# Rescheduling in the fused trunk: timed background steps, input norm of the first token block, attention operand prefetch and score column cuts

A Trainium2 kernel in Tile, reviewed for correctness before it was run.

## The reference

~~~python
import math
import jax, jax.numpy as jnp
from jax import lax
import numpy as np
D_MODEL = 1024
BATCH = 1
SEQ = 2048
DEPTH = 1
N_HEADS = 16
HEAD_DIM = D_MODEL // N_HEADS
N_MIXERS = 2
CHUNK = 64
LEFT_CHUNKS = 8
BAND = (LEFT_CHUNKS + 1) * CHUNK
REL_CLIP = 128
N_REL = (CHUNK - 1) + REL_CLIP + 1
Q_BLOCK = 128
D_FF = int(math.ceil(D_MODEL * 8 / 3 / 256) * 256)
N_A_LAYERS = (DEPTH + N_MIXERS - 1) // N_MIXERS
RMS_EPS = 1e-6
kernel_name = "hybrid_chunkattn_stickbreak_trunk"
def rms_norm(x, g):
    xf = x.astype(jnp.float32)
    y = xf * lax.rsqrt(jnp.mean(xf * xf, axis=-1, keepdims=True) + RMS_EPS)
    return (y * g.astype(jnp.float32)).astype(x.dtype)
def split_heads(h, w_qkv):
    b, s, _ = h.shape
    qkv = (h @ w_qkv).reshape(b, s, 3, N_HEADS, HEAD_DIM)
    qkv = jnp.transpose(qkv, (2, 0, 3, 1, 4))
    return qkv[0], qkv[1], qkv[2]
def merge_heads(o):
    b, h, s, d = o.shape
    return jnp.transpose(o, (0, 2, 1, 3)).reshape(b, s, h * d)
def chunk_relpos_attention(h, w_qkv, w_o, rel_bias):
    b, s, _ = h.shape
    n_chunks = s // CHUNK
    q, k, v = split_heads(h, w_qkv)
    i_idx = np.arange(CHUNK)[:, None]
    j_idx = np.arange(BAND)[None, :]
    rel = np.clip(LEFT_CHUNKS * CHUNK + i_idx - j_idx, -(CHUNK - 1), REL_CLIP) + (CHUNK - 1)
    bias = jnp.take(rel_bias, jnp.asarray(rel, dtype=jnp.int32), axis=1).astype(jnp.float32)
    scale = 1.0 / math.sqrt(HEAD_DIM)
    outs = []
    for c in range(n_chunks):
        k0 = max(0, (c - LEFT_CHUNKS) * CHUNK)
        k1 = (c + 1) * CHUNK
        n_keys = k1 - k0
        q_blk = q[:, :, c * CHUNK:(c + 1) * CHUNK]
        sc = jnp.einsum('bhqd,bhkd->bhqk', q_blk, k[:, :, k0:k1]).astype(jnp.float32) * scale
        sc = sc + bias[None, :, :, BAND - n_keys:]
        p = jax.nn.softmax(sc, axis=-1).astype(v.dtype)
        outs.append(jnp.einsum('bhqk,bhkd->bhqd', p, v[:, :, k0:k1]))
    o = jnp.concatenate(outs, axis=2)
    return merge_heads(o) @ w_o
def stick_breaking_attention(h, w_qkv, w_o):
    b, s, _ = h.shape
    q, k, v = split_heads(h, w_qkv)
    scale = 1.0 / math.sqrt(HEAD_DIM)
    outs = []
    for qb in range(s // Q_BLOCK):
        n_keys = (qb + 1) * Q_BLOCK
        q_blk = q[:, :, qb * Q_BLOCK:(qb + 1) * Q_BLOCK]
        z = jnp.einsum('bhqd,bhkd->bhqk', q_blk, k[:, :, :n_keys]).astype(jnp.float32) * scale
        t_pos = qb * Q_BLOCK + np.arange(Q_BLOCK)
        causal = jnp.asarray((np.arange(n_keys)[None, :] < t_pos[:, None])[None, None])
        log_keep = jnp.where(causal, jax.nn.log_sigmoid(-z), 0.0)
        suffix = lax.cumsum(log_keep, axis=3, reverse=True) - log_keep
        a = jnp.where(causal, jnp.exp(jax.nn.log_sigmoid(z) + suffix), 0.0).astype(v.dtype)
        outs.append(jnp.einsum('bhqk,bhkd->bhqd', a, v[:, :, :n_keys]))
    o = jnp.concatenate(outs, axis=2)
    return merge_heads(o) @ w_o
def swiglu(h, w_gate, w_up, w_down):
    return (jax.nn.silu(h @ w_gate) * (h @ w_up)) @ w_down
def setup_inputs(seed: int = 0) -> dict:
    key = jax.random.key(seed)
    ks = jax.random.split(key, 12)
    d, f = D_MODEL, D_FF
    nrm = lambda k, shape, fan: jax.random.normal(k, shape, jnp.float32) * (fan ** -0.5)
    gain = lambda k: 1.0 + 0.02 * jax.random.normal(k, (DEPTH, d), jnp.float32)
    return {
        "x": jax.random.normal(ks[0], (BATCH, SEQ, d), jnp.float32),
        "g_pre_mix": gain(ks[1]),
        "g_post_mix": gain(ks[2]),
        "w_qkv": nrm(ks[3], (DEPTH, d, 3 * d), d),
        "w_o": nrm(ks[4], (DEPTH, d, d), d),
        "rel_bias": 0.5 * jax.random.normal(ks[5], (N_A_LAYERS, N_HEADS, N_REL), jnp.float32),
        "g_pre_ffn": gain(ks[6]),
        "g_post_ffn": gain(ks[7]),
        "w_gate": nrm(ks[8], (DEPTH, d, f), d),
        "w_up": nrm(ks[9], (DEPTH, d, f), d),
        "w_down": nrm(ks[10], (DEPTH, f, d), f),
    }
def reference(x, g_pre_mix, g_post_mix, w_qkv, w_o, rel_bias, g_pre_ffn, g_post_ffn, w_gate, w_up, w_down):
    for i in range(DEPTH):
        h = rms_norm(x, g_pre_mix[i])
        if i % N_MIXERS == 0:
            m = chunk_relpos_attention(h, w_qkv[i], w_o[i], rel_bias[i // N_MIXERS])
        else:
            m = stick_breaking_attention(h, w_qkv[i], w_o[i])
        x = x + rms_norm(m, g_post_mix[i])
        h = rms_norm(x, g_pre_ffn[i])
        x = x + rms_norm(swiglu(h, w_gate[i], w_up[i], w_down[i]), g_post_ffn[i])
    return x
_drawn_inputs = setup_inputs
def setup_inputs(seed=0):
    import zlib
    import numpy as np
    out = dict(_drawn_inputs(seed))
    spreads = {}
    factors = {'g_post_mix': 3.414, 'g_pre_ffn': 3.305, 'g_post_ffn': 4.957}
    for name, (base, spread) in spreads.items():
        noise = np.random.default_rng([zlib.crc32(name.encode()), seed]).standard_normal(out[name].shape)
        drawn = base * np.exp(spread * noise) if base else spread * noise
        out[name] = __import__('jax').numpy.asarray(drawn.astype(out[name].dtype))
    for name, factor in factors.items():
        out[name] = (out[name] * factor).astype(out[name].dtype)
    return out
~~~

## The kernel before

This version passed the check below.

Parts that the change does not touch are left out, as marked.

~~~python
from collections import deque
from contextlib import ExitStack
import concourse.bass as bass
import concourse.tile as tile
from concourse import mybir
from concourse._compat import with_exitstack
from concourse.masks import make_identity
F32 = mybir.dt.float32
F32R = mybir.dt.float32r
I32 = mybir.dt.int32
AF = mybir.ActivationFunctionType
ALU = mybir.AluOpType
PSUM = bass.MemoryType.PSUM
DRAM = bass.MemoryType.DRAM
P = 128
D = 1024
SEQ = 2048
NH = 16
NPAIR = NH // 2
DFF = 2816
KT = D // P
HALF = 512
GROUP = 2 * HALF
NG = SEQ // GROUP
NQ = SEQ // HALF
NF = DFF // P
LEFT = 4
N_REL = 192
EXT = 768
EPS = 1e-6
GUESS = 0x5F3759DF - 0x00400000
BIG = 1.0e38
BLOCKS = ("B11", "B21", "T1", "T2", "B22", "T3", "T4")
FACTOR = {"B11": "A11", "B21": "A12", "T1": "S1", "T2": "S2", "B22": "S4", "T3": "S3", "T4": "A22"}
BLOCK_AT = {"A11": 0, "A21": 1, "A22": 2, "A12": 3}
# ... lines 36 to 50 left out
):
# ... lines 52 to 58 left out
    const = ctx.enter_context(tc.tile_pool(name="const", bufs=1))
    dram = ctx.enter_context(tc.tile_pool(name="dram", bufs=1, space=DRAM))
    wp = ctx.enter_context(tc.tile_pool(name="wp", bufs=2))
    hp = ctx.enter_context(tc.tile_pool(name="hp", bufs=2))
    xp = ctx.enter_context(tc.tile_pool(name="xp", bufs=2))
    ps = ctx.enter_context(tc.tile_pool(name="ps", bufs=2, space=PSUM))
    ident = const.tile([P, P], F32, name="ident")
    make_identity(nc, ident)
    neg_half = const.tile([P, 1], F32, name="neg_half")
    dve.memset(neg_half, -0.5)
    ones = const.tile([P, 1], F32, name="ones")
    dve.memset(ones, 1.0)
    gt = const.tile([P, 4, KT], F32, name="gt")
    sp.dma_start(gt, gains)
    PRE_MIX, POST_MIX, PRE_FFN, POST_FFN = range(4)
    x1_d = [dram.tile([P, KT, HALF], F32, name=f"x1_{i}") for i in range(2 * NG)]
    q_d = [[dram.tile([P, 2, HALF], F32, name=f"q_{p}_{n}") for p in range(NPAIR)] for n in range(NQ)]
    k_d = [[dram.tile([P, 2, HALF], F32, name=f"k_{p}_{n}") for p in range(NPAIR)] for n in range(NQ)]
    v_d = [dram.tile([P, 4, D], F32, name=f"v_{n}") for n in range(NQ)]
    o_d = [dram.tile([P, KT, HALF], F32, name=f"o_{n}") for n in range(NQ)]
    y_d = [dram.tile([P, KT, HALF], F32, name=f"y_{i}") for i in range(2)]
    a_d = [{n: dram.tile([P, NF // 2, HALF], F32, name=f"a{n}_{g}") for n in BLOCKS} for g in range(NG)]
    sum_d = {n: dram.tile([NF // 2, P, HALF], F32, name=f"d_{n}") for n in ("S1", "S2", "S3", "S4")}
    n_ht = [0]
    ext_d = dram.tile([NH, EXT], F32, name="ext_d")
    def bias_rows():
        ext = phase["fp"].tile([P, 1024], F32, tag="w4", name="ext", bufs=phase["w4"])[0:NH, 0:EXT]
# ... lines 86 to 99 left out
    def w_tile(name):
        t = wp.tile([P, 2, 1024], F32R, tag="w", name=f"w_{name}", bufs=4)
# ... lines 102 to 106 left out
    def fetch():
# ... lines 108 to 111 left out
        for c in range(2):
            here = slice(c * 1024, c * 1024 + 1024)
            if "fp" in phase:
                part = phase["fp"].tile([P, 1024], F32, tag="w4", name=f"raw_{n}_{c}", bufs=phase["w4"])
            else:
                part = phase["ap"].tile([P, 1024], F32, tag="raw", name=f"raw_{n}_{c}", bufs=2)
# ... lines 118 to 148 left out
    def dense_bank(n):
        if "psf" in phase and n % 2:
            return bank("mm")
        return ps.tile([P, HALF], F32, tag="mm", name="mm")
# ... lines 153 to 166 left out
    def drain():
        while later:
            later.popleft()[1]()
    def behind(w, n, lag, load, use):
        def one(k):
            def go():
                if k < n:
                    load(k)
# ... lines 175 to 177 left out
        return [one(k) for k in range(n + lag)]
    def pause(w):
        return [(w, lambda: None)]
    turn = [0]
    def scratch(name):
        n = turn[0] % (4 + phase.get("tmp", 0))
        turn[0] += 1
        if n >= 4:
            return phase["fp"].tile([P, HALF], F32, tag="tmp", name=name, bufs=phase["tmp"])
        return xp.tile([P, HALF], F32, tag="sc", name=name, bufs=4)
    def narrow(name):
        return scratch(name)[:, :HALF]
    def io(name):
        return xp.tile([P, HALF], F32, tag="io", name=name, bufs=3)
    def row_tile(tag, name):
        return phase["fp" if "fp" in phase else "ap"].tile([P, HALF], F32, tag=tag, name=name, bufs=1)
    def nrm_tile(name):
        return row_tile("nrm", name)
    def add_square(src, total, first, eng=dve, sq=None):
        if first:
            act.activation(total, src, AF.Square)
# ... lines 199 to 203 left out
    def rstd_steps(total, dst, wait=8.0, keep=None, bank=None, extra=None, then=None):
# ... lines 205 to 207 left out
        def by_token():
# ... lines 209 to 216 left out
            m = const.tile([P, 4], F32, tag="ms", name="ms", bufs=2)
            dve.tensor_scalar(m[:, :nb], pt[:, 0, :nb], 1.0 / D, EPS, op0=ALU.mult, op1=ALU.add)
            r[0] = const.tile([P, 4], F32, tag="rs", name="rs", bufs=2) if keep is None else keep
            pool.tensor_tensor(r[0][:, :nb], m[:, :nb], neg_half.to_broadcast([P, nb]), op=ALU.pow)
        def back():
            if then is None:
                spread(r[0], dst, bank)
            else:
                then(transposed(r[0], nb, bank))
        return [(1.0, by_token)] + pause(wait) + [(1.0, back)]
    def root_steps(total, w):
        t = {}
# ... lines 229 to 243 left out
        def square():
            dve.tensor_tensor(t["a"], t["y"], t["y"], op=ALU.mult)
        def scaled():
            dve.scalar_tensor_tensor(t["a"], t["a"], -1.0, total, op0=ALU.mult, op1=ALU.mult)
        def better(out):
# ... lines 249 to 253 left out
    def norm_bank(name):
        return ps.tile([P, 4, P], F32, tag="mm", name=name)
# ... lines 256 to 265 left out
    def hb_tile(n, dtype=F32R, shape=(2, 4, HALF)):
        n_ht[0] += 1
        pool_ = hp if n < 4 else phase["fp"]
        return pool_.tile([P, *shape], dtype, tag=f"hb{n}", name=f"hb{n}_{n_ht[0]}", bufs=1)
# ... lines 270 to 276 left out
    class Post:
        def __init__(self, y, total, gain, res, dst):
            self.y, self.total, self.gain, self.res, self.dst = y, total, gain, res, dst
        def finish(self, w, share):
            def one(dt):
                def go():
                    y, io = self.y[dt], self.res[:, dt, :]
                    dve.scalar_tensor_tensor(
# ... lines 285 to 292 left out
    SEQ_OF = (1, 0, 2, 3)
# ... lines 294 to 297 left out
    def bias_tile(n, h, t=None):
        fresh = t is not None or len(bias_bufs) < 4
        if t is None:
            if fresh:
                bias_bufs.append(phase["ap"].tile([P, 640], F32, name=f"bias{h}", bufs=1))
# ... lines 303 to 333 left out
    def first_banks():
        ring[:] = [phase["psa"].tile([P, HALF], F32, name=f"tt{n}", bufs=1) for n in range(2)]
        st_of[:] = [phase["pss"].tile([P, 2 * HALF], F32, name=f"st{h}", bufs=1) for h in range(2)]
    def later_banks():
        stack_s.close()
        phase["pss"] = stack_s.enter_context(tc.tile_pool(name="pss1", bufs=2, space=PSUM, reuse_waits="tile"))
        st_of[:] = [phase["pss"].tile([P, 3 * HALF], F32, name="st", bufs=1)] * 2
        ring.append(phase["pss"].tile([P, HALF], F32, name="tt2", bufs=1))
    class Attend:
# ... lines 343 to 348 left out
        def bank(self, name):
            if self.alone and name != "t5":
                return ps.tile([P, HALF], F32, tag="mm", name="tt")
# ... lines 352 to 355 left out
        def load(self, begin=False):
# ... lines 357 to 361 left out
            else:
                self.q = ap.tile([P, 4, HALF], F32R, tag="q", name=f"q_{n}_{p}", bufs=2)
                self.kk = ap.tile([P, 2, 2 * HALF], F32R, tag="k", name=f"k_{n}_{p}", bufs=2)
# ... lines 365 to 373 left out
            else:
                self.bias = [bias_tile(2 * jobs.index(self) + h, 2 * p + h) for h in range(2)]
            if p % 2 == 0:
                here = slice(p * P, p * P + 256)
                if begin:
                    v = rest[:, 0].rearrange("d a c -> d (a c)").rearrange("d (b c) -> d b c", b=8)
                else:
                    v = ap.tile([P, 8, 256], F32, tag="v", name=f"v_{n}_{p}", bufs=2)
# ... lines 382 to 388 left out
            return [(r, 4 - ib + r if r <= ib else r - 1 - ib) for r in range(5)]
        def scores(self, ib):
            ap = phase["ap"]
            q, kk = self.q, self.kk
            cols = slice(ib * P, ib * P + P)
            if self.prev:
                n, k0 = 640, ib * P
                cuts = [(P, 512, 768), (768, 1024, 1408)]
            else:
                n, k0 = (ib + 1) * P, HALF
                cuts = [(0, n), (512, 512 + n)]
            if self.alone:
                cuts = [(0, 512, 640)] * 2
            for h in range(2):
                c0, st = cuts[h][0], st_of[h]
                for a, b in zip(cuts[h][:-1], cuts[h][1:]):
                    key = slice(k0 + a - c0, k0 + b - c0)
                    pe.matmul(st[:, a:b], q[:, 2 * h, cols], kk[:, h, key], start=True, stop=False)
                    pe.matmul(st[:, a:b], q[:, 2 * h + 1, cols], kk[:, h, key], start=False, stop=True)
            rows = ap.tile([P, 8], F32, tag="rows", name="rows", bufs=4)
            for h in range(2):
                c0, st = cuts[h][0], st_of[h]
                sc = ap.tile([P, 640], F32, tag="sc", name="sc", bufs=8)
                nmax = rows[:, 4 + h : 5 + h]
                t = self.bias[h]
# ... lines 414 to 422 left out
            self.open = (ib, rows, n)
        def scaled(self):
            ib, rows, n = self.open
            dve.reciprocal(rows[:, 2:4], rows[:, 0:2])
# ... lines 427 to 431 left out
        def transposed(self, ib):
            if self.pT is None:
                t = xp.tile([P, 10 * HALF], F32, tag="big", name="pT", bufs=1)
# ... lines 435 to 438 left out
            for h in range(2):
                part = blocks[:4]
                tt = self.bank("tt").rearrange("p (a b) -> p a b", a=4)
                for u, (r, b) in enumerate(part):
                    pe.transpose(tt[:, u, :], sc[h][:, b * P : b * P + P], ident)
                dst = self.pT[:, h, 0 : len(part), cols]
                if h == 0:
                    dve.tensor_copy(dst, tt[:, : len(part), :])
                else:
                    act.activation(dst, tt[:, : len(part), :], AF.Copy)
            self.rest = (sc, blocks[4], cols) if self.prev else None
        def fifth(self):
# ... lines 451 to 457 left out
        def output(self):
# ... lines 459 to 467 left out
            for m, (r, kb, c0, c1) in enumerate(terms):
                for h in range(2):
                    c = (p % 2) * P + h * 64
                    pe.matmul(
                        po[heads[h], c0:c1], v[:, kb, c : c + 64], self.pT[:, h, r, c0:c1],
                        start=m == 0, stop=m == len(terms) - 1,
                    )
            if p == 0:
# ... lines 476 to 478 left out
    def o_quarter(n):
        src = ats[n]
        last = n == SEQ_OF[-1]
        osums[n] = row_tile("osum", f"osum_{n}") if SEQ_OF.index(n) % 2 else const.tile([P, HALF], F32, name=f"osum_{n}", tag="osum", bufs=1)
        for d2 in range(KT // 2):
            w = take()
            if last and d2 == KT // 2 - 1:
                back.ahead(-2)
            for dt in (2 * d2, 2 * d2 + 1):
                pt = dense_bank(dt)
                c = slice((dt % 2) * P, (dt % 2) * P + P)
                for k in range(KT):
                    products(pt, w.hi(k, c), w.lo(k, c), src.hi(k), src.lo(k), k == 0, k == KT - 1)
                    yield 3 * C512
                    if k == 3 and len(ready) == taken[0] and dt % 2:
                        part_split(0)
                    elif k == KT - 2 and dt % 2 and len(ready) > taken[0]:
                        part_split(1)
                t = io("y")
                act.activation(t, pt, AF.Copy)
                sp.dma_start(o_d[n][:, dt, :], t)
                add_square(pt, osums[n], dt == 0)
    class Blocks:
        def __init__(self, src, gain, slots):
            self.src, self.gain = src, gain
            self.slot = dict(zip(("B21", "B22", "T3", "T4", "B11", "T1", "T2"), slots))
            self.r = [const.tile([P, 4], F32, tag="hr", name="hr", bufs=8) for _ in range(2)]
            self.t, self.raw, self.done = {}, {}, set()
        def sums(self, w, on_all=False):
            steps = []
            if on_all:
                self.rows = []
            for t in range(2):
                c = {}
                def load(k, t=t, c=c):
                    c[k] = io("sum")
                    sp.dma_start(c[k], self.src[t][:, k, :])
                def use(k, c=c):
                    if k == 0 and on_all:
                        self.total = phase["fp"].tile([P, HALF], F32, tag="tot", name="row", bufs=2)
                        self.rows.append(self.total)
                    elif k == 0:
                        self.total = nrm_tile("total")
                    add_square(c.pop(k), self.total, k == 0)
                steps += behind(w, KT, 2, load, use)
                if on_all:
                    steps.append((0.0, lambda t=t: later.extendleft(reversed(root_steps(self.rows[t], 1.5)))))
                    continue
                steps.append((3.0, lambda t=t: rstd_steps(self.total, None, keep=self.r[t])[0][1]()))
            return steps
        def spreads(self):
            self.rows = []
            def one(t):
                row = phase["fp"].tile([P, HALF], F32, tag="tot", name="row", bufs=2)
                self.rows.append(row)
                spread(self.r[t], row)
            return [(1.0, lambda t=t: one(t)) for t in range(2)]
        def column(self, dst, t, k):
            sp.dma_start(dst, self.src[t][:, k, :])
        def norm(self, dst, t, k):
            dve.scalar_tensor_tensor(
                dst, dst, gt[:, self.gain, k : k + 1], self.rows[t], op0=ALU.mult, op1=ALU.mult
            )
        def put(self, name, k, src, scale=None):
# ... lines 543 to 549 left out
            dve.scalar_tensor_tensor(lo, src, scale, hi.bitcast(F32), op0=ALU.mult, op1=ALU.subtract)
        def build(self, part, w, prep, lazy=False):
            def raw(name, half, t, k0, each=1, here=(0, 4)):
                def go():
                    if name not in self.raw:
                        self.raw[name] = hb_tile(self.slot[name], F32)
                    self.raw[name, half] = self.raw[name][:, half]
                    for k in range(*here, each):
                        sp.dma_start(self.raw[name, half][:, k : k + each, :], self.src[t][:, k0 + k : k0 + k + each, :])
                return go
            def at(name, half, k):
                return self.raw[name, half][:, k, :]
            loads = {"L11": ("T3", 1, 0, 0), "L12": ("T3", 0, 1, 0), "L21": ("T4", 1, 0, 4), "L22": ("T4", 0, 1, 4)}
# ... lines 563 to 573 left out
            def b11(k):
                if not lazy:
                    prep(0, k, at("T3", 1, k))
                self.put("B11", k, at("T3", 1, k), gain(k))
                if lazy:
                    prep(0, k, at("T3", 1, k))
            def b21(k):
                if not lazy:
# ... lines 582 to 621 left out
        def all(self, w):
            steps, c = [], {}
            def load(k):
                c[k] = [io("b11"), io("b12"), io("b22"), narrow("b21")]
                each(self.column, k)
            def each(go, k):
                for dst, t, kk in zip(c[k], (0, 1, 1, 0), (k, k, k + 4, k + 4)):
                    go(dst, t, kk)
# ... lines 630 to 650 left out
    NC = NF // 2
# ... lines 652 to 686 left out
    def stored_items(src, key, ahead=None):
        def load(n):
            a = FACTOR[n]
            t = phase["fp"].tile([P, 1024], F32, tag="w4", name="raw4", bufs=phase["w4"])
# ... lines 691 to 698 left out
    def block_items(src, key, early=True, ahead=None):
        r = {}
        sums_d[key] = {a: dram.tile([P, 1024], F32, name=f"s_{key}_{a}") for a in ("S1", "S2", "S3", "S4")}
        def fetch_(names):
            for a in names:
                r[a] = phase["fp"].tile([P, 1024], F32, tag="w4", name="raw4", bufs=phase["w4"])
# ... lines 705 to 734 left out
    def down_stream(g, n, c):
        a = FACTOR[n]
        def load():
            raw, cols = narrow("raw_d"), narrow("raw_a")
            sp.dma_start(raw, w_d[BLOCK_AT[a], c] if a in BLOCK_AT else sum_d[a][c])
            sp.dma_start(cols, a_d[g][n][:, c, :])
            return raw, cols
        def make(got):
# ... lines 743 to 745 left out
            t = phase["fp"].tile([P, 2, HALF], F32R, tag="w4", name="a", bufs=phase["w4"])
# ... lines 747 to 749 left out
    def bank(name):
        return phase["psf"].tile([P, HALF], F32, tag="pd", name=name, bufs=6)
    def gate_up(g, b):
        big = xp.tile([P, 10, HALF], F32, tag="big", name="terms", bufs=1)
# ... lines 754 to 768 left out
        for c in range(NC):
# ... lines 770 to 787 left out
            def closing(pts, terms, then, op=ALU.subtract):
                def go(i):
                    dve.tensor_tensor(terms[i], pts[i], terms[i], op=op)
                    if i == 0:
# ... lines 792 to 796 left out
            def sum_(n, a, b_, to=None, op=ALU.subtract):
                t[n] = narrow(n) if to is None else to
                dve.tensor_tensor(t[n], a, b_, op=op)
            def c12(x_):
                t["B12"] = x_
                sum_("T1", t["B11"], x_)
                put("T1")
            def c22(x_):
                t["B22"] = x_
                put("B22")
# ... lines 807 to 809 left out
                put("T2")
            def c21(x_):
                t["B21"] = x_
                put("B21")
# ... lines 814 to 828 left out
    def down(g, store, between=lambda n: None):
        end = g == NG - 1
        p = xp.tile([P, 10, HALF], F32, tag="big", name="terms", bufs=1)
        p1, p5 = ([p[:, 4 * n + d, :] for d in range(4)] for n in range(2))
        whole = slice(0, HALF)
        def four(late=False):
            return [
                bank("pd") if d < 2 or not late else ps.tile([P, HALF], F32, tag="mm", name="pd")
# ... lines 837 to 896 left out
        if end:
            yield from product(pb, False, c12)
            between(0)
            p2 = four()
            yield from product(p2, True, lambda d, _: store(0, d, whole, add(p2[d], p1[d])))
        p4 = four(not end)
        yield from product(
            p4, True, lambda d, here: store(0, 4 + d, here, add(p4[d][:, here], u3[d][:, here])),
            (slice(0, HALF // 2), slice(HALF // 2, HALF)) if end else (whole,), 4 if end else 2,
        )
    class Late:
        def __init__(self, y, gain, res, dst, n=None):
            self.y, self.gain, self.res, self.dst, self.n = y, gain, res, dst, n
        def sums(self, w):
            c = {}
            def load(dt):
                c[dt] = io("y")
                sp.dma_start(c[dt], self.y[:, dt, :])
            def use(dt):
                if dt == 0:
                    self.total = nrm_tile("total")
                add_square(c.pop(dt), self.total, dt == 0)
            return behind(w, KT, 2, load, use)
        def rstd(self, wait):
            return [(0.0, lambda: later.extendleft(reversed(root_steps(self.total, wait))))]
        def rows(self, wait):
            def go():
                self.total = osums[self.n]
                later.extendleft(reversed(rstd_steps(self.total, self.total, wait)))
            return [(0.0, go)]
        def write(self, w, eng=dve):
            c = {}
            def load(dt):
                c[dt] = y, res = narrow("y"), io("res")
                sp.dma_start(y, self.y[:, dt, :])
                sp.dma_start(res, self.res[:, dt, :])
            def use(dt):
                y, res = c.pop(dt)
                dve.scalar_tensor_tensor(
                    y, y, gt[:, self.gain, dt : dt + 1], self.total, op0=ALU.mult, op1=ALU.mult
                )
                eng.tensor_tensor(y, res, y, op=ALU.add)
                sp.dma_start(self.dst[:, dt, :], y)
            return behind(w, KT, 2, load, use)
    rs, rows_of = [], {}
    def scaled(n, total, wait):
        def go():
            rows_of[n] = total
        return rstd_steps(total, total, wait, keep=rs[n]) + [(0.0, go)]
    def timed(*steps):
        out, now = [], 0.0
        for at, some in steps:
            for w, f in some:
                out.append((max(at - now, 0.0), f))
                now = max(at, now)
                at += w
        return out
    def values_of(g, b, big):
        s0, s1 = 2 * g, 2 * g + 1
        p1, z = ([big[:, 4 * n + m, :] for m in range(4)] for n in range(2))
        def put(n, m, u, a, b_, op=ALU.add):
            t = narrow("v")
            dve.tensor_tensor(t, a, b_, op=op)
            emit_v(n, m, u, t)
        def after(name, m, pt):
            if name == "B11":
                act.activation(p1[m], pt, AF.Copy)
            elif name == "B21":
                put(s0, m, 0, pt, p1[m])
            elif name == "T1":
                act.activation(z[m], pt, AF.Copy)
            elif name == "T2":
                dve.tensor_tensor(p1[m], p1[m], pt, op=ALU.subtract)
                dve.tensor_tensor(z[m], z[m], p1[m], op=ALU.add)
# ... lines 971 to 977 left out
        for name in BLOCKS:
            b.need(name)
            w = [front.take() for _ in range(2)]
            begin = g == 0 and name == "B11"
            for part in [range(4)] if begin else [range(2), range(2, 4)]:
                pts = {m: bank("pv") for m in part}
# ... lines 984 to 990 left out
    def queries_keys(g, b, big, after):
        def product(pts, name, first, then):
            hi, lo = front.take()
            for i in range(2):
                for k in range(4):
                    c = slice(i * HALF + k * P, i * HALF + k * P + P)
                    products(
                        pts[i], hi[:, c], lo[:, c], b.t[name][:, 0, k, :], b.t[name][:, 1, k, :],
                        first and k == 0, k == 3, not first,
                    )
                    yield 3 * C512
                then(i)
        for c in range(NPAIR // 2):
            at = 6 * (c % 2)
            p1, u2 = ([big[:, n + i, :] for i in range(2)] for n in (at, 4))
            p5 = [big[:, (2, 8)[c % 2] + i, :] for i in range(2)]
            s0, s1 = 2 * g, 2 * g + 1
# ... lines 1008 to 1012 left out
            def closing(pts, terms, n, p, op=ALU.subtract):
                def go(i):
                    dve.tensor_tensor(terms[i], pts[i], terms[i], op=op)
                    emit_qk(n, p, i, terms[i], terms[i])
                return go
            pa, pc = ([bank(n) for _ in range(2)] for n in ("pa", "pc"))
            pb = []
            def t2():
                pb.extend(bank("pb") for _ in range(2))
                return pb
            steps = (
                ("B11", lambda: pa, True, copy(pa, p1)),
                ("B21", lambda: pa, False, lambda i: emit_qk(s0, 2 * c, i, pa[i])),
                ("T1", lambda: pc, True, copy(pc, p5)),
                ("T2", t2, True, u),
                ("B22", lambda: pc, False, closing(pc, u2, s1, 2 * c, ALU.add)),
                ("T3", lambda: pb, False, closing(pb, p5, s1, 2 * c + 1)),
                ("T4", lambda: pb, False, closing(pb, p1, s0, 2 * c + 1)),
            )
            for name, pts, first, then in steps:
                yield from product(pts(), name, first, then)
                if c == NPAIR // 2 - 1:
                    after(name)
    SLOTS = [(1, 4, 5, 6, 0, 2, 3), (3, 6, 0, 1, 2, 4, 5)]
    def project():
        warm = ps.tile([P, HALF], F32, tag="mm", name="warm")
        for _ in range(20):
            pe.matmul(warm[:, 0:P], ident, ident, start=True, stop=True)
        groups = [Blocks([x[2 * g + t] for t in range(2)], PRE_MIX, SLOTS[g]) for g in range(NG)]
        for g in range(NG):
            for t in range(2):
                rs.append(groups[g].r[t])
        totals = {}
        def prepare(g):
            def prep(t, k, x_):
                if g == t == k == 0:
                    totals[0] = phase["fp"].tile([P, HALF], F32, tag="tot", name="total", bufs=2)
                if g == t == 0:
                    add_square(x_, totals[0], k == 0)
            return prep
        def build(g, part, w=0.0):
            return groups[g].build(part, w, prepare(g), True)
        def now(steps):
            for _, f in steps:
                f()
        def roots(n, w):
            def go():
                later.extendleft(reversed(scaled(n, totals[n], w)))
            return [(0.0, go)]
        def roots_by_tokens(n, w, back, room=None):
            c = {}
            def load(b):
                if b == 0:
                    c["sum"] = const.tile([P, 4], F32, tag="ssq", name="ssq", bufs=2)
                c[b] = room or phase["fp"].tile([P, D], F32, tag="w4", name="xt", bufs=phase["w4"])
                sp.dma_start(c[b], xt[4 * n + b])
            def use(b):
                act.activation(c[b], c[b], AF.Square, accum_out=c["sum"][:, b : b + 1])
            def root():
                m = const.tile([P, 4], F32, tag="ms", name="ms", bufs=2)
                dve.tensor_scalar(m, c["sum"], 1.0 / D, EPS, op0=ALU.mult, op1=ALU.add)
                pool.tensor_tensor(rs[n], m, neg_half.to_broadcast([P, 4]), op=ALU.pow)
            def row():
                if n < 2:
                    rows_of[n] = phase["fp"].tile([P, HALF], F32, tag="tot", name="row", bufs=2)
                else:
                    rows_of[n] = io("row")
                spread(rs[n], rows_of[n])
            lag = 0 if room else 1
            return behind(w, 4, lag, load, use) + [(w, root)] + pause(back) + [(1.0, row)]
        front.ahead(-8)
        now(build(0, "L110"))
        front.ahead(-7)
        now(build(0, "L111"))
        for n in (-6, -5):
            front.ahead(n)
        now(build(0, "L21"))
        front.ahead(-4)
        now(build(0, "L12"))
        front.ahead(-3)
        now(build(0, "L22"))
        for k, (_, f) in enumerate(build(0, "B11")):
            f()
            if k == 0:
                front.ahead(-2)
        big = xp.tile([P, 10, HALF], F32, tag="big", name="terms", bufs=1)
        spare = big[:, 8:10, :].rearrange("p a c -> p (a c)")
        later.extend(timed(
            (1.0, build(0, "B21", 2.5)), (14.0, build(0, "T1", 3.5)[:1]), (17.0, roots(0, 14.0)),
            (20.0, build(0, "T1", 3.0)[1:]), (30.0, build(0, "T2", 3.5)), (45.0, roots_by_tokens(1, 0.5, 8.0, spare)),
            (52.0, build(0, "B22", 2.0)), (62.0, build(0, "T4", 2.0)), (71.0, build(0, "T3", 1.0)),
            (100.0, [(0.0, bias_rows)]),
        ))
        for g in range(NG):
            if g:
                big = xp.tile([P, 10, HALF], F32, tag="big", name="terms", bufs=1)
            yield from values_of(g, groups[g], big)
            drain()
            if g == 0:
                later.extend(pause(50.0) + roots_by_tokens(2, 8.0, 4.0) + pause(10.0) + roots_by_tokens(3, 8.0, 4.0))
            def after(name, g=g):
                if g + 1 == NG:
                    if name == "T1":
                        jobs[0].load(True)
                    return
                if name == "B11":
                    now(build(1, "L11") + build(1, "L12"))
                elif name == "B21":
                    now(build(1, "L21") + build(1, "L22"))
                elif name == "T1":
                    later.extend(timed((0.5, build(1, "B11", 1.8))))
                elif name == "T4":
                    later.extend(timed(
                        (0.5, build(1, "B21", 2.2)), (11.0, build(1, "T1", 2.5)), (24.0, build(1, "T2", 4.0)),
                        (42.0, build(1, "B22", 2.5)), (53.0, build(1, "T4", 2.5)), (64.0, build(1, "T3", 2.0)),
                    ))
            yield from queries_keys(g, groups[g], big, after)
    def ffn():
        for g in range(NG):
            i = 2 * g
            if g == 0:
                later.extend(pause(12.0))
                for n in (NQ - 2, NQ - 1):
                    later.extend(lates[n].rows(5.0) + lates[n].write(12.0))
                later.extend(pause(24.0) + blocks[1].sums(10.0, True))
            else:
                for late in halves:
                    later.extend(late.sums(10.0) + late.rstd(1.5) + late.write(14.0))
            yield from gate_up(g, blocks[g])
            drain()
            if g == 0:
                halves = [Late(y_d[t], POST_FFN, x1_d[i + t], out[i + t]) for t in range(2)]
                later.extend(blocks[1].all(12.0))
                def spill(t, dt, here, put):
                    dst = narrow("y")
# ... lines 1148 to 1152 left out
            N = HALF // 2
# ... lines 1154 to 1156 left out
            for t in range(2):
                sp.dma_start(res[t], x1_d[i + t])
                total.append(phase["fp"].tile([P, HALF], F32, tag="tot", name="total", bufs=2))
            def keep(t, dt, here, put):
                put(y[t][:, dt, here])
                if t == 0 and dt == KT - 1:
                    last_sq[here.start] = narrow("sq")[:, : here.stop - here.start]
                    act.activation(last_sq[here.start], y[t][:, dt, here], AF.Square)
# ... lines 1165 to 1170 left out
            def finish(r, here, n):
# ... lines 1172 to 1178 left out
                return [lambda k=k: one(k, pool if k < KT - 2 * n else dve) for k in range(0, KT, 2)]
            def roots(here, then):
                return rstd_steps(
                    total[0][:, here], None, 3.0, extra=last_sq[here.start], then=then,
# ... lines 1183 to 1204 left out
    def open_ffn(n):
        phase["w4"], phase["tmp"] = ((8, 3), (6, 5))[n]
        phase["fp"] = stack_f[n].enter_context(tc.tile_pool(name=f"fp{n}", bufs=2, reuse_waits="tile"))
        phase["psf"] = stack_f[n].enter_context(tc.tile_pool(name=f"psf{n}", bufs=2, space=PSUM, reuse_waits="tile"))
# ... lines 1209 to 1213 left out
    for g in range(NG):
        items.extend(v_items(g))
        for c in range(NPAIR // 2):
            ahead = {"B11": (6, 2), "T1": (6, 2)} if c == 0 else None
            items.extend(stored_items(w_qk[c], f"q{c}", ahead) if g else block_items(w_qk[c], f"q{c}", True, ahead))
    front, items = Stream(items), []
    for g in range(NG):
        items.extend(i for c in range(NC) for i in (stored_items if g else block_items)(w_gu[c], f"g{c}"))
        items.extend(down_stream(g, n, c) for n in down_order(g) for c in range(NC))
    back = Stream(items)
    stack_a, stack_s, stack_f = ExitStack(), ExitStack(), [ExitStack(), ExitStack()]
    ctx.enter_context(tc.manual_schedule(engines={mybir.EngineType.PE}))
    jobs = [Attend(n, p) for n in SEQ_OF for p in range(NPAIR)]
    open_ffn(0)
    sums_, done = weight_sums(), 0.0
    for c in project():
        tick(c / (3 * C512))
        done += c / (3 * C512)
        if 110.0 < done and not 285.0 < done < 350.0 and done % 8.0 < 1.0:
            next(sums_, None)
    drain()
    stack_f[0].close()
    phase.clear()
    phase["ap"] = stack_a.enter_context(tc.tile_pool(name="ap", bufs=2, reuse_waits="tile"))
    phase["psa"] = stack_a.enter_context(tc.tile_pool(name="psa", bufs=2, space=PSUM, reuse_waits="tile"))
    phase["pss"] = stack_s.enter_context(tc.tile_pool(name="pss0", bufs=2, space=PSUM, reuse_waits="tile"))
# ... lines 1240 to 1242 left out
    def fill(t):
        owed[0] += t
        while owed[0] > 0:
# ... lines 1246 to 1248 left out
                return
            left[0] -= c
            owed[0] -= c
            tick(c / (3 * C512))
    slots = 4 * len(jobs)
    per = slots // NQ
    AHEAD = 3
    def ahead(t):
        if t == per:
            later_banks()
        if t < slots:
            jobs[t // 4].scores(t % 4)
            if t % 4 == 1 and t // 4 + 1 < len(jobs):
                jobs[t // 4 + 1].load()
    for t in range(AHEAD):
        ahead(t)
        if t < AHEAD - 1:
            jobs[0].scaled()
    for t in range(slots):
        share = left[0] / max(per - t % per - 1, 1)
        if t > 0 and t % 4 == 0:
            fill(0.5 * share)
            low = jobs[t // 4 - 1].output()
            if t % per == 0:
                n = t // per - 1
                fill(1e9)
                drain()
                work, left[0] = o_quarter(SEQ_OF[n]), KT * KT * 3 * C512
                if n > 0:
                    late = lates[SEQ_OF[n - 1]]
                    later.extend(late.rows(4.0) + late.write(3.0, pool))
                if n == 2:
                    later.extend(blocks[0].sums(2.0))
        if t == 16:
            fetch()
        elif t in (20, 22):
            part_split(t // 2 - 10)
        job = jobs[t // 4]
        job.transposed(t % 4)
        if t + AHEAD - 1 < slots:
            jobs[(t + AHEAD - 1) // 4].scaled()
        ahead(t + AHEAD)
        if t > 0 and t % 4 == 0:
            low()
        fill(0.5 * share)
        job.fifth()
        if t % 4 < 3:
            fill(0.5 * share)
    jobs[-1].output()()
    fill(1e9)
    drain()
# ... lines 1300 to 1304 left out
    open_ffn(1)
    first = lambda part, w: blocks[0].build(part, w, lambda t, k, x_: blocks[0].norm(x_, t, k))
    for part in ("L11", "L21", "L12", "L22"):
        first(part, 0.0)[0][1]()
        if part == "L11":
            fetch()
    later.extend(blocks[0].spreads() + timed(
        (3.0, first("B11", 2.5)), (15.0, first("B21", 2.5)), (28.0, first("T1", 4.0))
    ))
    for c in o_quarter(NQ - 1):
# ... lines 1315 to 1323 left out
_INS = ["x", "xt", "gains", "w_qk", "w_v", "w_o", "rel_bias", "w_gu", "w_d"]
# ... lines 1325 to 1360 left out
def kernel(**inputs):
# ... lines 1362 to 1367 left out
    for name in _INS:
        v = np.ascontiguousarray(laid[name])
        arrays[f"in_{name}"] = v
        args.append(nc.dram_tensor(f"in_{name}", v.shape, mybir.dt.from_np(v.dtype), kind="ExternalInput").ap())
    out = nc.dram_tensor("out_dram", (SEQ // HALF, P, KT, HALF), F32, kind="ExternalOutput").ap()
# ... lines 1373 to 1378 left out
~~~

## The change

The change evens out background work beside the matmul stream. `timed` now merges its step lists by time instead of running them one list after another. The first token block takes its RMS scale from `xt` by `roots_by_tokens`, as the other three blocks already do, so the squares in `prepare` and the old `scaled` and `roots` go away. Attention operands are loaded two jobs ahead, and the lone-phase scores use a 384 + 256 column cut instead of 512 + 128. Several waits before dependent PE steps are lengthened.

~~~diff
--- before.py
+++ after.py
@@ -397,9 +397,9 @@
             else:
                 n, k0 = (ib + 1) * P, HALF
                 cuts = [(0, n), (512, 512 + n)]
             if self.alone:
-                cuts = [(0, 512, 640)] * 2
+                cuts = [(P, 512, 768)] * 2
             for h in range(2):
                 c0, st = cuts[h][0], st_of[h]
                 for a, b in zip(cuts[h][:-1], cuts[h][1:]):
                     key = slice(k0 + a - c0, k0 + b - c0)
@@ -523,9 +523,9 @@
                 steps += behind(w, KT, 2, load, use)
                 if on_all:
                     steps.append((0.0, lambda t=t: later.extendleft(reversed(root_steps(self.rows[t], 1.5)))))
                     continue
-                steps.append((3.0, lambda t=t: rstd_steps(self.total, None, keep=self.r[t])[0][1]()))
+                steps.append((10.0, lambda t=t: rstd_steps(self.total, None, keep=self.r[t])[0][1]()))
             return steps
         def spreads(self):
             self.rows = []
             def one(t):
@@ -938,19 +938,19 @@
                 eng.tensor_tensor(y, res, y, op=ALU.add)
                 sp.dma_start(self.dst[:, dt, :], y)
             return behind(w, KT, 2, load, use)
     rs, rows_of = [], {}
-    def scaled(n, total, wait):
-        def go():
-            rows_of[n] = total
-        return rstd_steps(total, total, wait, keep=rs[n]) + [(0.0, go)]
     def timed(*steps):
-        out, now = [], 0.0
+        placed = []
         for at, some in steps:
             for w, f in some:
-                out.append((max(at - now, 0.0), f))
-                now = max(at, now)
+                placed.append((at, f))
                 at += w
+        placed.sort(key=lambda s: s[0])
+        out, now = [], 0.0
+        for at, f in placed:
+            out.append((at - now, f))
+            now = at
         return out
     def values_of(g, b, big):
         s0, s1 = 2 * g, 2 * g + 1
         p1, z = ([big[:, 4 * n + m, :] for m in range(4)] for n in range(2))
@@ -1041,25 +1041,13 @@
         groups = [Blocks([x[2 * g + t] for t in range(2)], PRE_MIX, SLOTS[g]) for g in range(NG)]
         for g in range(NG):
             for t in range(2):
                 rs.append(groups[g].r[t])
-        totals = {}
-        def prepare(g):
-            def prep(t, k, x_):
-                if g == t == k == 0:
-                    totals[0] = phase["fp"].tile([P, HALF], F32, tag="tot", name="total", bufs=2)
-                if g == t == 0:
-                    add_square(x_, totals[0], k == 0)
-            return prep
         def build(g, part, w=0.0):
-            return groups[g].build(part, w, prepare(g), True)
+            return groups[g].build(part, w, lambda t, k, x_: None, True)
         def now(steps):
             for _, f in steps:
                 f()
-        def roots(n, w):
-            def go():
-                later.extendleft(reversed(scaled(n, totals[n], w)))
-            return [(0.0, go)]
         def roots_by_tokens(n, w, back, room=None):
             c = {}
             def load(b):
                 if b == 0:
@@ -1097,10 +1085,10 @@
                 front.ahead(-2)
         big = xp.tile([P, 10, HALF], F32, tag="big", name="terms", bufs=1)
         spare = big[:, 8:10, :].rearrange("p a c -> p (a c)")
         later.extend(timed(
-            (1.0, build(0, "B21", 2.5)), (14.0, build(0, "T1", 3.5)[:1]), (17.0, roots(0, 14.0)),
-            (20.0, build(0, "T1", 3.0)[1:]), (30.0, build(0, "T2", 3.5)), (45.0, roots_by_tokens(1, 0.5, 8.0, spare)),
+            (1.0, build(0, "B21", 2.5)), (14.0, build(0, "T1", 3.5)[:1]), (9.0, roots_by_tokens(0, 2.0, 20.0, spare)),
+            (20.0, build(0, "T1", 3.0)[1:]), (30.0, build(0, "T2", 3.5)), (45.0, roots_by_tokens(1, 1.0, 12.0, spare)),
             (52.0, build(0, "B22", 2.0)), (62.0, build(0, "T4", 2.0)), (71.0, build(0, "T3", 1.0)),
             (100.0, [(0.0, bias_rows)]),
         ))
         for g in range(NG):
@@ -1108,9 +1096,9 @@
                 big = xp.tile([P, 10, HALF], F32, tag="big", name="terms", bufs=1)
             yield from values_of(g, groups[g], big)
             drain()
             if g == 0:
-                later.extend(pause(50.0) + roots_by_tokens(2, 8.0, 4.0) + pause(10.0) + roots_by_tokens(3, 8.0, 4.0))
+                later.extend(pause(50.0) + roots_by_tokens(2, 8.0, 12.0) + pause(10.0) + roots_by_tokens(3, 8.0, 12.0))
             def after(name, g=g):
                 if g + 1 == NG:
                     if name == "T1":
                         jobs[0].load(True)
@@ -1257,10 +1245,11 @@
         if t == per:
             later_banks()
         if t < slots:
             jobs[t // 4].scores(t % 4)
-            if t % 4 == 1 and t // 4 + 1 < len(jobs):
-                jobs[t // 4 + 1].load()
+            if t % 4 == 3 and t // 4 + 2 < len(jobs):
+                jobs[t // 4 + 2].load()
+    jobs[1].load()
     for t in range(AHEAD):
         ahead(t)
         if t < AHEAD - 1:
             jobs[0].scaled()
~~~

## The check

The check is the build for the chip, then a run in the instruction-level simulator with its race detector on. The run must end, and the outputs must be finite and agree with the reference within bounds. The ways it can end:

A. it passes
B. a data race: two accesses to the same memory (SBUF, PSUM or DRAM) that nothing orders, a PSUM bank conflict among them
C. a semaphore race: a wait that different increments can meet, or an increment or clear that is not ordered with a wait and can change what the wait sees
D. deadlock or hang: instructions wait on each other for ever, whether the build finds the cycle, the simulator stops, or the run times out
E. NaN or inf turns up in an output or on the way
F. wrong values: finite, but they differ from the reference by more than the check allows
G. a read of memory that was never written or still holds another tile's data, or an access out of bounds
H. the build refuses the kernel: no space, an operand or instruction that the hardware rules do not allow, or a check of the builder such as low-precision accumulation
I. the chip stops the program with an error

## The review, before the run

**Score cuts.** In the lone phase each head has its own two-bank tile, `st_of[h]` of `[P, 2 * HALF]`.
- With `(P, 512, 768)` the groups write columns 128–511 in bank 0 and 512–767 in bank 1, so neither crosses a bank.
- The key slice is `k0 + a - c0`, giving `ib*P + 0..384` and `ib*P + 384..640`. All 640 keys are covered once.
- The later code re-reads `c0, st = cuts[h][0], st_of[h]`. The shared-bank case already runs with `c0 = 128` for head 0, so the consumer handles an offset.
- Columns 0–127 stay unwritten, and nothing shown reads them.

**Operand prefetch.** `load` for job j+2 now follows `scores(3)` of job j.
- `q` and `kk` have `bufs=2` and are read only in `scores`. Job j's slots have had their last read emitted, and job j+1 holds the other pair.
- Four bias buffers at two per job means job j+2 reuses job j's. The previous schedule loaded job j+1 in the middle of job j, so the indexing cannot alias neighbouring jobs.
- `v` is the tight one: `bufs=2`, one tile per two jobs. Job i loads inside main slot t = 4(i−2), through `ahead(t + AHEAD)`. The tile it displaces served jobs i−4 and i−3.
- `low = jobs[t // 4 - 1].output()` in that same slot is the output of job i−3. Its matmuls precede `ahead`, so two tiles are live at most.
- Coverage: job 0 loads in `project`, job 1 by the new explicit call, and jobs 2–31 at t//4 = 0–29.

**Sorted `timed`.** The danger is reordering dependent builds. `build` works on four k slices, since the raw tiles are `(2, 4, HALF)`.
- First group: B21 at 1–8.5, T1 at 14 and 20–26, T2 at 30–40.5, B22 at 52–58, T4 at 62–68, T3 at 71–74.
- Only the norm steps interleave; no build overtakes another. Even a fifth step per list would not overlap.
- Second group: 0.5–7.1, 11–18.5, 24–36, 42–49.5, 53–60.5, 64–70. The FFN call is also disjoint. The sort is stable.

**First block's norm.** `rs[0]` must be written in program order before the first `emit_v(s0, …)`.
- B11 takes 16 units and the first B21 output lands near unit 20.
- The new steps fall at 9, 11, 13 and 15, with `root` at 17. The old `by_token` came at about 18, so the margin is no smaller.
- The second block's `root` is at 49, and B22, the earliest likely consumer, starts at 64.
- The rows come at 39 and 62. They are read in `queries_keys`, after `drain()`.
- Tag `tot` still holds two tiles: two rows instead of one total and one row.
- `ssq` and `ms` have two slots and short lives.

**`spare`.** `big[:, 8:10, :]` is disjoint from `p1` and `z` (0–7) in `values_of`. In `queries_keys` columns 8–9 are used as `p5`, after the drain. The eight load/square pairs share it serially, ordered by Tile's tracked dependencies. `xt[4 * n + b]` already reached index 15 for n = 3, so indices 0–3 exist, with the same token layout.

**Longer waits.** The blocks 2 and 3 sequence ends near unit 166 instead of 150 of the 224 in `queries_keys`. That is before the T1 hook at 192 and before group 1 needs `rs[2]` and `rs[3]`. The 10.0 in `sums` leaves list order alone; `self.total` is replaced only after the `rstd` step that reads it. Leftovers go to `drain()`.

**Removed names.** The outer `scaled`, `totals` and `prepare` have no remaining visible use. `Attend.scaled` is a separate method. The no-op `prep` has the same signature.

**Numerics.** Square with `accum_out`, mean plus EPS, and pow −0.5 is the path already used for the other token blocks.

Least trusted place: the unit-17 `root` against the unit-20 reader, with the `v` slot turnover next.

Chances: A 0.88, B 0.02, C 0.01, D 0.03, E 0.01, F 0.02, G 0.02, H 0.01, I 0.00.

Forecast: A.

## The result

The version passed the check.

## An earlier try

An earlier version of this change read memory that it had not written, or went out of bounds:

~~~text
RuntimeError: Attempt to read data for sbuf tensor hr_281 (id: 12) accessed memory that's uninitialized
~~~

From that version to this one:

~~~diff
--- before.py
+++ after.py
@@ -933,29 +933,29 @@
             def use(dt):
                 y, res = c.pop(dt)
                 dve.scalar_tensor_tensor(
                     y, y, gt[:, self.gain, dt : dt + 1], self.total, op0=ALU.mult, op1=ALU.mult
                 )
                 eng.tensor_tensor(y, res, y, op=ALU.add)
                 sp.dma_start(self.dst[:, dt, :], y)
             return behind(w, KT, 2, load, use)
     rs, rows_of = [], {}
-    def scaled(n, total, wait):
-        def go():
-            rows_of[n] = total
-        return rstd_steps(total, total, wait, keep=rs[n]) + [(0.0, go)]
     def timed(*steps):
-        out, now = [], 0.0
+        placed = []
         for at, some in steps:
             for w, f in some:
-                out.append((max(at - now, 0.0), f))
-                now = max(at, now)
+                placed.append((at, f))
                 at += w
+        placed.sort(key=lambda s: s[0])
+        out, now = [], 0.0
+        for at, f in placed:
+            out.append((at - now, f))
+            now = at
         return out
     def values_of(g, b, big):
         s0, s1 = 2 * g, 2 * g + 1
         p1, z = ([big[:, 4 * n + m, :] for m in range(4)] for n in range(2))
         def put(n, m, u, a, b_, op=ALU.add):
             t = narrow("v")
             dve.tensor_tensor(t, a, b_, op=op)
             emit_v(n, m, u, t)
         def after(name, m, pt):
@@ -1036,35 +1036,23 @@
     SLOTS = [(1, 4, 5, 6, 0, 2, 3), (3, 6, 0, 1, 2, 4, 5)]
     def project():
         warm = ps.tile([P, HALF], F32, tag="mm", name="warm")
         for _ in range(20):
             pe.matmul(warm[:, 0:P], ident, ident, start=True, stop=True)
         groups = [Blocks([x[2 * g + t] for t in range(2)], PRE_MIX, SLOTS[g]) for g in range(NG)]
         for g in range(NG):
             for t in range(2):
                 rs.append(groups[g].r[t])
-        totals = {}
-        def prepare(g):
-            def prep(t, k, x_):
-                if g == t == k == 0:
-                    totals[0] = phase["fp"].tile([P, HALF], F32, tag="tot", name="total", bufs=2)
-                if g == t == 0:
-                    add_square(x_, totals[0], k == 0)
-            return prep
         def build(g, part, w=0.0):
-            return groups[g].build(part, w, prepare(g), True)
+            return groups[g].build(part, w, lambda t, k, x_: None, True)
         def now(steps):
             for _, f in steps:
                 f()
-        def roots(n, w):
-            def go():
-                later.extendleft(reversed(scaled(n, totals[n], w)))
-            return [(0.0, go)]
         def roots_by_tokens(n, w, back, room=None):
             c = {}
             def load(b):
                 if b == 0:
                     c["sum"] = const.tile([P, 4], F32, tag="ssq", name="ssq", bufs=2)
                 c[b] = room or phase["fp"].tile([P, D], F32, tag="w4", name="xt", bufs=phase["w4"])
                 sp.dma_start(c[b], xt[4 * n + b])
             def use(b):
                 act.activation(c[b], c[b], AF.Square, accum_out=c["sum"][:, b : b + 1])
@@ -1092,20 +1080,20 @@
         front.ahead(-3)
         now(build(0, "L22"))
         for k, (_, f) in enumerate(build(0, "B11")):
             f()
             if k == 0:
                 front.ahead(-2)
         big = xp.tile([P, 10, HALF], F32, tag="big", name="terms", bufs=1)
         spare = big[:, 8:10, :].rearrange("p a c -> p (a c)")
         later.extend(timed(
-            (1.0, build(0, "B21", 2.5)), (14.0, build(0, "T1", 3.5)[:1]), (22.0, roots(0, 12.0)),
-            (20.0, build(0, "T1", 3.0)[1:]), (30.0, build(0, "T2", 3.5)), (45.0, roots_by_tokens(1, 0.5, 8.0, spare)),
+            (1.0, build(0, "B21", 2.5)), (14.0, build(0, "T1", 3.5)[:1]), (9.0, roots_by_tokens(0, 2.0, 20.0, spare)),
+            (20.0, build(0, "T1", 3.0)[1:]), (30.0, build(0, "T2", 3.5)), (45.0, roots_by_tokens(1, 1.0, 12.0, spare)),
             (52.0, build(0, "B22", 2.0)), (62.0, build(0, "T4", 2.0)), (71.0, build(0, "T3", 1.0)),
             (100.0, [(0.0, bias_rows)]),
         ))
         for g in range(NG):
             if g:
                 big = xp.tile([P, 10, HALF], F32, tag="big", name="terms", bufs=1)
             yield from values_of(g, groups[g], big)
             drain()
             if g == 0:
~~~

## Which parts matter

Each of these was run through the same check:

- the change without its part at lines 401 to 401 (from `cuts = [(0, 512, 640)] * 2`) of the kernel before: passed the check
- the change without its part at lines 527 to 527 (from `steps.append((3.0, lambda t=t: rstd_steps(self.total, None, keep=self.`) of the kernel before: passed the check
- the change without its part at lines 942 to 1054 (from `def scaled(n, total, wait):`) of the kernel before: passed the check

## Why

**The first block's norm.** The riskiest edge is the write of `rs[0]` against its first reader. The writer is now `pool.tensor_tensor(rs[n], m, neg_half.to_broadcast([P, 4]), op=ALU.pow)` in `root`. The reader comes with `put(s0, m, 0, pt, p1[m])`, which calls `emit_v` for the first B21 outputs.

These steps are popped from `later` while matmul time passes, so the delays decide program order. Tile then orders a read only behind a write already in the program.

- In `roots_by_tokens(0, 2.0, 20.0, spare)` at 9.0, four steps fall at 9, 11, 13 and 15, and `root` falls at 17.
- B11 covers four outputs of four k slices, 16 units. B21 runs in parts of two outputs, so its first output ends at about 20 to 24, depending on a loop order in lines left out.
- 17 lies before that range.

The earlier try shows the slip. It had `(22.0, roots(0, 12.0))`. `roots` pushed `rstd_steps` to the front of the queue, and its first step carries weight 1.0. So `by_token`, which writes `keep=rs[n]`, came at about 23, inside that range. The run stopped on a read of uninitialised `hr_281`, and `hr` is the tag of `self.r`. The version before had 17.0 there, giving about 18, and passed.

The message does not say which `hr` tile it was. `rs[0]` fits best. By the weights alone, the steps inserted by `roots` delayed the second block's root by about 14 units in that try and by about 16 in the version before, which passed.

**The sorted `timed`.** Sorting is not what saves `rs[0]`. The run that kept the old `scaled`, `timed` and `prepare` but took the new call passed. By the old rule, `T1[:1]` at 14 sets `now`, the four steps fall at 14, 14, 14 and 15, and `root` still falls at 17. In that run the rest of T1 falls behind `row`, at 39. T1 is wanted near 32, so something must pull it forward. `b.need(name)` is the likely place, but its body is left out.

In the tested version the sort is stable, and, counting four steps a block, no block's build overtakes another's: B21 ends at 8.5, T1 at 26, T2 at 40.5, B22 at 58, T4 at 68.

**Operand prefetch.** `load` for job j+2 follows `scores(3)` of job j, the last reader of that job's `q` and `kk` slots.

For `v`, job i loads in slot t = 4(i−2). The displaced tile's last user is job i−3, whose matmuls are emitted by `low = jobs[t // 4 - 1].output()` earlier in the same slot. Loading two scores earlier would place the third `v` tile ahead of that release in code order, and its DMA would have to wait on matmuls still to be issued (not run). No run removed this part alone.

**Score cuts.** `(P, 512, 768)` keeps each group in one bank of the head's own two-bank tile, and `k0 + a - c0` covers keys 0–383 and 384–639 counted from `k0`. A cut that raised `c0` to `P` and left the end at 640 would leave the last 128 keys without scores (not run). The old cut also passed.

**Longer waits.** The 10.0 in `sums` lengthens the wait before each root step, which also delays the steps queued behind it. The run with 3.0 passed. The 12.0 waits for blocks 2 and 3 were not removed alone. They end by count near unit 166, before group 1 needs the scales.

The evidence does not settle how many units of slack remain for `rs[0]`, nor whether any part helps speed.

## On a chip

No run time is shown, so the pass does not tell whether the longer waits and earlier loads shorten the run on a chip. The units in `timed` count issued matmul work, as `tick(c / (3 * C512))` shows, so they fix the order in which the code writes its instructions and not the overlap a chip will reach. The Trainium skill ("Trainium Kernel Development and Optimization") asks for profiling on hardware for that.

## The review in hindsight

The forecast was right. The step that decided it was the count for `rs[0]`: "The new steps fall at 9, 11, 13 and 15, with `root` at 17", set against a first reader "near unit 20". The earlier try supports that this was the edge to count, since a writer at about 23 there went with a read of an uninitialised `hr` tile. Naming it the least trusted place was also right.

The `v` count, placing `output()` of job i−3 before `ahead` in the same slot, closed the other doubtful place with lines that are printed.

One point is thinner than it reads. The reader at unit 20 assumes that each output finishes its four slices before the next begins. With slices outermost it would be nearer 23. Either order leaves 17 in front, so the conclusion stands.

The review gave no old time for the second block's root. It did not note that the old `roots` inserted its own waits at the front of the queue and so shifted every later step. By the weights alone, that shift puts the second block's old root near 63, against 49 now.

## What to carry to other kernels

When background steps are queued by time beside a main stream, count for each value the position of its write and of its first read in the issued program; a write moved from 18 to 23 units here coincides with a read of uninitialised memory. Count the weights of steps that a step inserts at the front of the queue, because they delay everything behind it. When loads move earlier, check that the last reader of the slot being reused is already emitted in code order.
